# A change to a kernel

A Trainium2 kernel in raw Bass. Each change is traced through the code before it is run; then its result is given, and at the end why.

## The inputs

From the reference program:

~~~python
D_MODEL = 2048
BATCH = 1
SEQ = 256
DEPTH = 2
DEC_BATCH = 8
DEC_SEQ = 1
PAST_LEN = 2048
PAGE_SIZE = 128
N_A_LAYERS = DEPTH // 2
N_B_LAYERS = DEPTH - N_A_LAYERS
RMS_EPS = 1e-6
D_POOL = D_MODEL
POOL_WINDOWS = (2, 4, 8, 16)
N_POOL_GROUPS = len(POOL_WINDOWS)
POOL_GROUP_DIM = D_POOL // N_POOL_GROUPS
POOL_STATE = max(POOL_WINDOWS) - 1
HEAD_DIM = 128
DIL_PATTERNS = ((128, 1), (512, 4), (2048, 16))
N_DIL_GROUPS = len(DIL_PATTERNS)
HEADS_PER_GROUP = D_MODEL // 256
N_KV_HEADS = HEADS_PER_GROUP // 2
KV_DIM = N_KV_HEADS * HEAD_DIM
DIL_BLOCK = 128
MAX_WINDOW = max(w for w, _ in DIL_PATTERNS)
N_MEM = 256
MEM_HEADS = 4
MEM_HEAD_DIM = 128
MEM_DIM = MEM_HEADS * MEM_HEAD_DIM
D_FF = -(-8 * D_MODEL // (3 * 256)) * 256
kernel_name = 'yoco_pool_dilated_mem_decoder_step'
~~~

The reference program's inputs, by name, type and shape:

~~~text
x_prompt: float32 [1, 256, 2048]
x_sample: float32 [8, 1, 2048]
mem_prompt: float32 [1, 256, 2048]
state_pool: float32 [1, 8, 15, 2048]
cache_win_k: float32 [8, 2048, 4, 128]
cache_win_v: float32 [8, 2048, 4, 128]
cache_mem_k: float32 [2, 8, 256, 4, 128]
cache_mem_v: float32 [2, 8, 256, 4, 128]
norm_mix: float32 [2, 2048]
norm_mem_q: float32 [2, 2048]
norm_mem_kv: float32 [2, 2048]
norm_ffn: float32 [2, 2048]
pool_w_in: float32 [1, 2048, 2048]
pool_w_group: float32 [1, 4, 512, 512]
pool_scale: float32 [1, 2048]
pool_w_out: float32 [1, 2048, 2048]
norm_kv: float32 [2048]
w_k_shared: float32 [2048, 512]
w_v_shared: float32 [2048, 512]
dil_w_q: float32 [1, 2048, 3072]
dil_w_o: float32 [1, 1024, 2048]
mem_w_q: float32 [2, 2048, 512]
mem_w_k: float32 [2, 2048, 512]
mem_w_v: float32 [2, 2048, 512]
mem_w_o: float32 [2, 512, 2048]
ffn_w_gate: float32 [2, 2048, 5632]
ffn_w_up: float32 [2, 2048, 5632]
ffn_w_down: float32 [2, 5632, 2048]
norm_final: float32 [2048]
~~~

## The kernel

This version passes the check below. Parts that the changes do not touch are left out, as marked.

~~~python
from contextlib import ExitStack
import numpy as np
import concourse.bass as bass
from concourse import mybir
F32 = mybir.dt.float32
F32R = mybir.dt.float32r
ALU = mybir.AluOpType
ACT = mybir.ActivationFunctionType
AX = mybir.AxisListType
P = 128
D = 2048
DC = D // P
TP = 256
TS = 8
T = TP + TS
FF = 5632
FC = FF // P
MEMD = 512
NH_MEM = 4
KVH = 4
# ... lines 21 to 23 left out
PAST = 2048
WIN_KEYS = 128
NST = 15
# ... lines 27 to 30 left out
NSPLIT = 4
PARTS = (16, 16, 12)
GAIN = {"memkv": (0, 16), "mix": (32, 48), "memq": (64, 80), "ffn": (96, 112), "kv": (128,), "final": (144,),
        "scale": (160,)}
PHASES = [
    ("memload", 0, 4),
# ... lines 37 to 46 stand in the diff
    ("y", 0, 6),
]
N0, G0 = {}, {}
_n = _g = 0
for _name, _nb, _ni in PHASES:
    N0[_name], G0[_name] = _n, _g
# ... lines 53 to 55 left out
TURN0, _t = {}, 0
for _name, _nb, _ni in PHASES:
    if _nb == 0:
        TURN0[_name] = _t
        _t += _ni
CACHED = [(("mem", 0), 7), (("mem", 1), 8), (("x", 0), 4), (("x", 1), 1), (("x", 2), 3), (("state", 0), 2)]
for _l in range(2):
    CACHED += [((f"mk{_l}", i), s) for i, s in enumerate((9, 10, 5, 9))]
    CACHED += [((f"mv{_l}", i), s) for i, s in enumerate((0, 1, 2, 9))]
    if _l == 0:
        CACHED += [(("dk", b), (b - 1) % 5 if b else 6) for b in range(TS)]
        CACHED += [(("dv", b), (b + 7) % 5) for b in range(TS)]
# ... lines 68 to 71 left out
    CACHED_LAND[_k] = _c[_s]
H0 = {"p": 0, "z": 8, "m0": 16, "f0": 21, "dil": 43, "m1": 52, "f1": 57}
GEN = {"memkv0": 0, "mix0": 1, "memq0": 2, "ffn0": 3, "kv": 4, "mix1": 5, "memq1": 6, "ffn1": 7}
E0 = {"m0": 0, "dil": NH_MEM + 2, "m1": NH_MEM + 2 + NH + 2}
SC0 = {"m0": 0, "dil": TS, "m1": 2 * TS}
VU0 = {"m0": 0, "dil": TS, "m1": 2 * TS}
# ... lines 78 to 83 stand in the diff
    ctx = ExitStack()
    with ctx:
        def sb(name, shape, dt=F32):
            return ctx.enter_context(nc.sbuf_tensor(name, shape, dt))
        def sem(name):
            return ctx.enter_context(nc.semaphore(name))
# ... lines 90 to 103 left out
        att = sb("att", [P, 16 * T])
# ... lines 105 to 107 left out
        KT = kv_flat[:, 0:KVH * T].rearrange("p (h t) -> p h t", h=KVH)
        V = kv_flat[:, KVH * T:KVH * T + 2 * MEMD].rearrange("p (c k) -> p c k", c=2)
        mask = sb("mask", [P, NG, 2 * P])
        ident = sb("ident", [P, P])
        ones = sb("ones", [P, P])
        gains = sb("gains", [P, 176])
        R = sb("R", [P, T])
        Rc = sb("Rc", [P, 3])
# ... lines 116 to 118 left out
        tmp = sb("tmp", [P, 2360])
# ... lines 120 to 131 left out
        upF = tmp[:, 4 * T:6 * T].rearrange("p (m t) -> p m t", m=2)
        UP = TP + 16
        U, Ta, Tb = (tmp[:, i * 2 * UP:(i + 1) * 2 * UP].rearrange("p (m t) -> p m t", m=2) for i in range(3))
        wsum = tmp[:, 6 * UP:6 * UP + 128].rearrange("p (m b) -> p m b", m=DC)
        ut = tmp[:, 6 * UP + 128:6 * UP + 128 + DC * 23].rearrange("p (m t) -> p m t", m=DC)
        usm = tmp[:, 2200:2216].rearrange("p (m b) -> p m b", m=2)
        us2 = tmp[:, 2216:2232].rearrange("p (m b) -> p m b", m=2)
        invc = tmp[:, 2232:2296].rearrange("p (g t) -> p g t", g=4)
        stage = att[:, 0:1024]
        stage2 = att[:, 1024:2048]
        stage_m = tmp[:, 0:1024]
# ... lines 143 to 149 stand in the diff
        Pm = tmp[:, 0:1024].rearrange("p (a q j) -> p a q j", a=2, q=2)
        PTm = tmp[:, 1024:1536].rearrange("p (k t) -> p k t", k=2)
        PsD = tmp[:, 0:774].rearrange("p (b g j) -> p b g j", b=2, g=NG)
        PsDf = tmp[:, 0:774].rearrange("p (b j) -> p b j", b=2)
        PTzD = tmp[:, 776:1544].rearrange("p (g b k h) -> p g b k h", g=NG, b=TS, k=KVH)
# ... lines 155 to 160 stand in the diff
        PsM = sq[:, :, 0:TP]
        acc = ctx.enter_context(nc.psum_tensor("acc", [P, 4, 512], F32))
        ab = ctx.enter_context(nc.psum_tensor("ab", [P, 4, 512], F32))
        ident_in, gains_in, mask_in = sem("ident_in"), sem("gains_in"), sem("mask_in")
        raw_in = [sem(f"raw_in{i}") for i in range(NSPLIT)]
        hi_ready, lo_ready = sem("hi_ready"), sem("lo_ready")
        half_used = sem("half_used")
        turned = sem("turned")
        acc_free = sem("acc_free")
        high_ready, low_ready = sem("high_ready"), sem("low_ready")
        xs_ready = sem("xs_ready")
        h_ready = sem("h_ready")
        ssq_ready, stat_ready, std_ready = sem("ssq_ready"), sem("stat_ready"), sem("std_ready")
        silu_ready = sem("silu_ready")
        zeros_ready = sem("zeros_ready")
        s_ready, s_free = sem("s_ready"), sem("s_free")
        nb_ready, e_ready, p_ready = sem("nb_ready"), sem("e_ready"), sem("p_ready")
        t_ready, pt_ready = sem("t_ready"), sem("pt_ready")
        o_ready, os_ready = sem("o_ready"), sem("os_ready")
        scored = sem("scored")
        kt_ready, kt_free = sem("kt_ready"), sem("kt_free")
        qz_ready = sem("qz_ready")
        v_used = sem("v_used")
        cached_in = [sem(f"cached_in{i}") for i in range(11)]
        y_ready = sem("y_ready")
        y_out = [sem("y_out0"), sem("y_out1")]
        rms_ready = sem("rms_ready")
# ... lines 188 to 193 stand in the diff
            seen = {}
            def following(eng, which):
                seen[which.name] = seen.get(which.name, 0) + 1
                eng.wait_ge(which, seen[which.name])
            return following
        def kcols(w, k0, nk, c0, nco):
            return w[k0 * P:(k0 + nk) * P, c0:c0 + nco].rearrange("(k p) c -> p k c", p=P)
        def pair_block(w, j, i):
            return kcols(w, 8 * i, 8, 256 * j, 256)
        def quad_block(w, i, k0=0):
            return kcols(w, k0, 4, 512 * i, 512)
        def weight_source(n):
# ... lines 206 to 209 left out
            if name[:4] == "memv":
                return kcols(a["mem_w_v"][int(name[4])], 4 * i, 4, 0, 512)
            if name == "win":
                return pair_block(a["pool_w_in"][0], i // 2, i % 2)
            if name == "grp":
                return a["pool_w_group"][0, i].rearrange("(k p) c -> p k c", p=P)
            if name == "wout":
                return pair_block(a["pool_w_out"][0], i // 2, i % 2)
            if name[:2] == "mq":
                return pair_block(a["mem_w_q"][int(name[2])], i // 2, i % 2)
            if name[:2] == "mo":
                return quad_block(a["mem_w_o"][int(name[2])], i)
# ... lines 222 to 228 stand in the diff
            if name == "do":
                return kcols(a["dil_w_o"][0], 0, 8, 256 * i, 256)
            layer, kind, part = int(name[1]), name[2], int(name[3])
            f0 = sum(PARTS[:part])
            if kind == "g":
                w = a["ffn_w_gate"] if i % 4 < 2 else a["ffn_w_up"]
                return kcols(w[layer], 8 * (i % 2), 8, (f0 + 2 * (i // 4)) * P, 256)
            if part < 2:
                return kcols(a["ffn_w_down"][layer], f0 + 8 * (i % 2), 8, 256 * (i // 2), 256)
            return kcols(a["ffn_w_down"][layer], f0 + 4 * (i % 3), 4, 512 * (i // 3), 512)
# ... lines 239 to 256 left out
        def load_cached(eng, key):
# ... lines 258 to 266 left out
            elif kind == "x":
                eng.dma_start(cached(key)[0:TS, :], a["x_sample"][:, 0, :]).then_inc(done, 16)
            elif kind == "state":
                eng.dma_start(cached(key)[0:TS * NST, :], a["state_pool"][0].rearrange("b t c -> (b t) c")).then_inc(done, 16)
# ... lines 271 to 274 left out
            else:
                src = a["cache_win_k" if kind == "dk" else "cache_win_v"][i].rearrange("t h d -> t (h d)")
                for g, d in enumerate(DILS):
                    rows = src[PAST - WIN_KEYS * d:PAST, :].rearrange("(p q) c -> p q c", q=d)[:, 0, :]
                    eng.dma_start(cached(key, g), rows).then_inc(done, 16)
        def cached_landed(eng, key):
            eng.wait_ge(cached_in[CACHED_SLOT[key]], CACHED_LAND[key])
        def landed(eng, n, more=0):
            eng.wait_ge(raw_in[n % NSPLIT], more * 4 + 16 * (n // NSPLIT + 1))
        xg = xs_flat[:, 0:DC * T].rearrange("p (m t) -> p m t", m=DC)
        def output_item(k):
            c, j = divmod(k, 2)
            rows, dst = (P, raw[:, c, :]) if c < 2 else (TS, att[0:TS, 0:D])
            g = G0["y"] + k
            banks = ab if c == 1 else acc
# ... lines 290 to 293 left out
        def _(eng):
            def load_block(n):
# ... lines 296 to 298 left out
                eng.dma_start(raw_as(n % NSPLIT, src.shape[1]), src).then_inc(raw_in[n % NSPLIT], 16)
            def loop_blocks(name, turns, per, source):
                with eng.Fori(0, turns) as i:
                    for j in range(per):
# ... lines 303 to 305 left out
                        eng.dma_start(raw_as(n % NSPLIT, src.shape[1]), src).then_inc(raw_in[n % NSPLIT], 16)
# ... lines 307 to 315 left out
            eng.dma_start(ident[:, :], a["c_ident"]).then_inc(ident_in, 16)
# ... lines 317 to 347 left out
        def _(eng):
# ... lines 349 to 353 left out
            def upto(n):
                while at[0] <= min(n, NBLOCKS - 1):
                    hi(at[0])
                    at[0] += 1
            def root(k, width=T, cols=0):
                eng.wait_ge(stat_ready, k)
                if width:
                    last = nc.scalar.activation(std[:, 0:width], ab[:, 3, 0:width], ACT.Sqrt, bias=eps[:, :], scale=1.0 / D)
                if cols:
                    last = nc.scalar.activation(stdc[:, 0:2], ab[:, 3, 300:302], ACT.Sqrt, bias=eps[:, :], scale=1.0 / D)
                if cols == 3:
                    last = nc.scalar.activation(stdc[0:TS, 2:3], ab[0:TS, 3, 302:303], ACT.Sqrt, bias=eps[0:TS, :],
                                                scale=1.0 / D)
                last.then_inc(std_ready, 1)
            def softmax_exp(parts):
                following(eng, nb_ready)
                for out, in_, b, d in parts:
# ... lines 371 to 376 stand in the diff
            def memory_keys_turned(l, b):
                eng.wait_ge(kt_ready, KT0[f"m{l}"] + b + 1)
                src = ab[:, 0:2, :] if b < 4 else acc[:, 2 * (G0[f"mq{l}"] % 2):2 * (G0[f"mq{l}"] % 2) + 2, :]
                nc.scalar.copy(KTm(b).rearrange("p h j -> p (h j)"), src.rearrange("p b c -> p (b c)")).then_inc(kt_free, 1)
            def memory_queries(l):
# ... lines 382 to 385 left out
                root(STAT[f"memq{l}"])
# ... lines 387 to 411 left out
            def ffn(l):
                for part in range(3):
                    n, g, turns = N0[f"f{l}g{part}"], G0[f"f{l}g{part}"], PARTS[part] // 2
                    def turn(i):
# ... lines 416 to 420 left out
                        eng.wait_ge(acc_free, 2 * i + (g + 1))
# ... lines 422 to 440 left out
            eng.wait_ge(acc_free, G0["xload"] + 1)
# ... lines 442 to 453 left out
            for gi in range(4):
                upto(N0["grp"] + gi + 2)
                for j in range(2):
                    g = G0["grp"] + 2 * gi + j
                    eng.wait_ge(half_used, 2 * (N0["grp"] + gi) + 1 + j)
                    eng.wait_ge(h_ready, 8 + (2 * gi - 1 + j if gi else 0))
                    eng.wait_ge(acc_free, g)
                    for m in range(2):
                        c = GAIN["scale"][0] + 4 * gi + 2 * j + m
                        last = nc.scalar.activation(zF[:, j, m, :], acc[:, 2 * (g % 2) + m, 0:T], ACT.Copy, scale=gains[:, c:c + 1])
                    last.then_inc(acc_free, 1)
            memory_queries(0)
# ... lines 466 to 482 stand in the diff
            def dil_keys(b):
                if b == 2:
                    eng.wait_ge(s_ready, NH_MEM + NH)
                if b >= 4:
                    eng.wait_ge(scored, SC0["dil"] + b - 3)
                nc.scalar.copy(KTb(b)[:, :, P].rearrange("p (g k) -> p g k", g=NG),
                               KT[:, :, TP + b].rearrange("p (o k) -> p o k", o=1).to_broadcast([P, NG, KVH]))
                for part in range(2):
                    g = gk + 2 * b + part
                    eng.wait_ge(turned, TURN0["dk"] + 2 * b + part + 1)
# ... lines 493 to 514 left out
            for k in range(1, 6, 2):
                eng.wait_ge(turned, TURN0["y"] + k + 1)
                if k == 1:
                    eng.wait_ge(rms_ready, 1)
                rows, dst, src, r = output_item(k)
                nc.scalar.activation(dst, src, ACT.Copy, scale=r).then_inc(y_out[1], 1)
        @block.tensor
        def _(eng):
# ... lines 523 to 527 left out
            def item_free(g, more=0):
                if g >= 2:
                    eng.wait_ge(acc_free, more + (g - 1))
# ... lines 531 to 536 left out
            def xtile(k, width=T):
                return xs[:, k, 0, 0:width], xs[:, k, 1, 0:width]
            def htile(k, width=T):
                h, k = (hA, k) if k < 8 else (hB, k - 8)
                return h[:, k, 0, 0:width], h[:, k, 1, 0:width]
            def xs_wait(gen):
                return lambda k: eng.wait_ge(xs_ready, 16 * GEN[gen] + k + 1)
            def h_wait(base):
                return lambda k: eng.wait_ge(h_ready, base + k // 2 + 1) if k % 2 == 0 else None
            def pair_item(n, g, nb, tile, ready=None, nmore=0, gmore=0, width=T, after_first=None, halves=None):
                item_free(g, gmore)
                for i in range(nb):
                    block_ready(n + i, nmore)
                    for k in range(8):
                        if ready is not None:
                            ready(8 * i + k)
                        for m in range(2):
                            last = products(acc[:, 2 * (g % 2) + m, 0:width], (n + i) % NSPLIT, k * 256 + m * P,
                                            tile(8 * i + k, width), i == k == 0, i == nb - 1 and k == 7)
                        if k % 4 == 3:
                            last.then_inc(half_used, 1)
                            if halves is not None and 2 * i + k // 4 in halves:
                                halves[2 * i + k // 4]()
                    if i == 0 and after_first is not None:
                        after_first()
            def pair_phase(name, items, nb, tile, ready=None, width=T, after_first=None):
                for j in range(items):
                    pair_item(N0[name] + nb * j, G0[name] + j, nb, tile, ready if j == 0 else None, width=width,
                              after_first=after_first if j == 0 else None)
# ... lines 566 to 583 left out
            def value_phase(name, samples, tile=None):
                n, g = N0[name], G0[name]
                item_free(g)
                if samples:
                    item_free(g + 1)
                for i in range(4):
                    block_ready(n + i)
                    s = (n + i) % NSPLIT
                    for c in range(3 if samples else 2):
                        out, t0, tn = (acc[:, 2 * (g % 2) + c, :], c * P, P) if c < 2 else (acc[0:TS, 2 * ((g + 1) % 2), :], TP, TS)
                        for k in range(4):
                            x_hi, x_lo = (part[:, t0:t0 + tn] for part in (tile or xtile)(4 * i + k))
                            w_hi, w_lo = whi[:, s, k * 512:(k + 1) * 512], wlo[:, s, k * 512:(k + 1) * 512]
                            mm(out, x_hi, w_hi, start=i == k == 0, stop=False)
                            mm(out, x_hi, w_lo, start=False, stop=False)
# ... lines 599 to 604 stand in the diff
                    last = nc.tensor.transpose(acc[0:rows, 2 * (g % 2) + j // 4, (j % 4) * P:(j % 4) * P + n],
                                               src, ident[0:src.shape[0], 0:src.shape[0]])
                last.then_inc(turned, 1)
            def statistics(k, width=T, cols=0):
                eng.wait_ge(ssq_ready, k)
                for m in range(2 if width else 0):
                    last = mm(ab[:, 3, 0:width], ones[:, :], ssq[:, m, 0:width], start=m == 0, stop=m == 1)
                for c in range(cols):
                    tn = P if c < 2 else TS
                    for m in range(2):
                        last = mm(ab[0:tn, 3, 300 + c:301 + c], ssq[:, m, c * P:c * P + tn], ones[:, 0:1],
                                  start=m == 0, stop=m == 1)
                last.then_inc(stat_ready, 1)
            def mem_attention(l):
# ... lines 619 to 621 left out
                def scores(h):
                    eng.wait_ge(acc_free, g + h // 2 + 1)
# ... lines 624 to 646 left out
                def turn_keys(b):
                    key = (f"mk{l}", b // 2)
                    cached_landed(eng, key)
                    if b == 4:
                        eng.wait_ge(acc_free, g + 1)
                    elif b:
                        eng.wait_ge(kt_free, k0 + b)
                    rows = cached(key).rearrange("p (b k c) -> p b k c", b=2, k=2)
# ... lines 655 to 660 left out
                def sample_scores(q):
                    eng.wait_ge(qz_ready, l + 1)
                    eng.wait_ge(kt_free, k0 + TS)
# ... lines 664 to 675 left out
                def sample_values(q, between=None):
# ... lines 677 to 679 left out
                    for k in range(2):
                        for h in range(NH_MEM):
                            for b in range(4 * q, 4 * q + 4):
                                rows = cached((f"mv{l}", b // 2)).rearrange("p (b k c) -> p b k c", b=2, k=2)
# ... lines 684 to 690 left out
                def turn_outputs(q):
                    following(eng, os_ready)
                    nc.tensor.transpose(ab[:, q, TP:TP + P], Os[:, q, :], ident[:, :]).then_inc(t_ready, 1)
                pair_item(n, g, 2, xtile, xs_wait(f"memq{l}"), after_first=lambda: statistics(STAT[f"memq{l}"]),
                          halves={b: lambda b=b: turn_keys(b) for b in range(4)})
                pair_item(n + 2, g + 1, 2, xtile,
                          halves={0: lambda: (scores(0), scores(1)), 1: lambda: turn_keys(4),
# ... lines 698 to 710 left out
                weigh(3)
                sample_values(0)
                turn_samples(1)
                sample_values(1, lambda: turn_outputs(0))
                turn_outputs(1)
            hd = H0["dil"]
# ... lines 717 to 723 stand in the diff
                       start=True, stop=True)
                for g in range(NG):
                    last = mm(ab[:, 2, g * P:(g + 1) * P], qd[:, a_, g, hh, 0:P], KT[:, kv, 0:P], start=True, stop=True)
                last.then_inc(s_ready, 1)
            def dil_turn(h):
                following(eng, p_ready)
                if h:
                    eng.wait_ge(h_ready, hd + h)
                for j, c in enumerate((TP, 0, P)):
                    last = nc.tensor.transpose(ab[:, 3, j * P:(j + 1) * P], Pn[:, c:c + P], ident[:, :])
                last.then_inc(t_ready, 1)
            def dil_out(h):
# ... lines 736 to 738 left out
                mm(ab[:, 3, P:TP], V[:, 1, v], PT[:, TP:TP + P], start=False, stop=True).then_inc(o_ready, 1)
# ... lines 740 to 745 left out
            def dil_sample_scores(q):
                eng.wait_ge(acc_free, gk + 8 * q + 8)
# ... lines 748 to 779 left out
            def dil_turn_outputs(q):
                following(eng, os_ready)
                nc.tensor.transpose(acc[:, q, 0:P], Os[:, q, :], ident[:, :]).then_inc(t_ready, 1)
# ... lines 783 to 814 left out
            pair_item(N0["memk0"], G0["memk0"], 2, xtile, xs_wait("memkv0"), width=TP)
            statistics(STAT["mem"], TP, 2)
            pair_item(N0["memk0"] + 2, G0["memk0"] + 1, 2, xtile, width=TP)
            def memory_keys_out(l):
                eng.wait_ge(acc_free, G0[f"memk{l}"] + 2)
# ... lines 820 to 823 left out
            pair_phase("memk1", 2, 2, htile, lambda k: eng.wait_ge(low_ready, k // 2 + 1), TP)
            for c in range(3):
                cached_landed(eng, ("x", c))
                rows = cached(("x", c))
# ... lines 828 to 831 left out
                else:
                    item_free(G0["xt"] + 4)
                    for m in range(DC):
                        last = nc.tensor.transpose(acc[:, 2 * ((G0["xt"] + 4) % 2), TS * m:TS * (m + 1)],
                                                   rows[0:TS, m * P:(m + 1) * P], ident[0:TS, 0:TS])
                    last.then_inc(turned, 1)
            cached_landed(eng, ("state", 0))
            for j in range(2):
                turn_item(G0["st"] + j, [(P, m, TS * NST, cached(("state", 0))[0:TS * NST, (8 * j + m) * P:(8 * j + m + 1) * P])
                                         for m in range(8)])
            value_phase("memv1", False, htile)
            memory_keys_out(1)
# ... lines 844 to 852 stand in the diff
                    turns = PARTS[part] // 2
                    if part == 0:
                        pair_item(N0[g_], G0[g_], 2, xtile, xs_wait(f"ffn{l}"), after_first=lambda: statistics(STAT[f"ffn{l}"]))
                        pair_item(N0[g_] + 2, G0[g_] + 1, 2, xtile)
                        with eng.Fori(1, turns) as i:
                            for j in range(2):
                                pair_item(N0[g_] + 2 * j, G0[g_] + j, 2, xtile, nmore=4 * i, gmore=2 * i)
                    else:
                        pair_loop(g_, turns, 2, xtile)
                    base = H0[f"f{l}"] + sum(PARTS[:part]) // 2
                    if part < 2:
                        pair_loop(d_, 4, 2, htile, h_wait(base))
                    else:
                        for q in range(4):
                            quad_item(N0[d_] + 3 * q, G0[d_] + 2 * q, 3, htile, h_wait(base) if q == 0 else None)
            def mem_layer(l):
                mem_attention(l)
                eng.wait_ge(h_ready, H0[f"m{l}"] + 5)
                for i in range(4):
# ... lines 872 to 889 stand in the diff
            eng.wait_ge(h_ready, hd + NH + 1)
            pair_phase("do", 8, 1, htile)
            mem_layer(1)
            for k in range(6):
                c, j = divmod(k, 2)
                g = G0["y"] + k
                eng.wait_ge(y_ready, 4 * j + 4)
                if k == 3:
                    statistics(STAT["final"], 0, 3)
                if k < 2:
                    item_free(g)
                elif k == 3:
                    eng.wait_ge(std_ready, STAT["final"])
                elif k > 3:
                    eng.wait_ge(y_out[k % 2], 1)
                rows, t0 = (P, c * P) if c < 2 else (TS, TP)
# ... lines 906 to 908 left out
                last.then_inc(turned, 1)
        @block.vector
        def _(eng):
# ... lines 912 to 918 left out
            def upto(n):
                while at[0] <= min(n, NBLOCKS - 1):
                    lo(at[0])
                    at[0] += 1
            def block_used(n, more=0, half=2):
                eng.wait_ge(half_used, more * 2 + (2 * n + half))
            def banks(g, width=T):
                return acc[:, 2 * (g % 2):2 * (g % 2) + 2, 0:width]
            def columns(g):
                return acc[:, 2 * (g % 2):2 * (g % 2) + 2, :].rearrange("p b (s c) -> p (b s) c", c=P)
            def twice(ap):
                return ap.rearrange("p (o t) -> p o t", o=1).to_broadcast([P, 2, ap.shape[1]])
            def rms(k, width=T, cols=0, signal=None):
                eng.wait_ge(std_ready, k)
                if width:
                    v.reciprocal(R[:, 0:width], std[:, 0:width])
                if cols:
                    v.reciprocal(Rc[:, 0:2], stdc[:, 0:2])
                if cols == 3:
                    last = v.reciprocal(Rc[0:TS, 2:3], stdc[0:TS, 2:3])
                    if signal is not None:
                        last.then_inc(signal, 1)
                eng.drain()
            def split_x(gain, m0, width=T):
# ... lines 943 to 947 left out
                for m in (m0, m0 + 1):
                    v.scalar_tensor_tensor(out=dst(m, 1), in0=x[:, m, 0:width], scalar=gains[:, gain + m:gain + m + 1],
                                           in1=dst(m, 0).bitcast(F32), op0=ALU.mult, op1=ALU.subtract).then_inc(xs_ready, 1)
            def add_x(g, m0, gain=None):
                dst = x[:, m0:m0 + 2, :]
                v.tensor_tensor(dst, banks(g), dst, ALU.add).then_inc(acc_free, 1)
# ... lines 954 to 965 left out
            def stage_item(g, k, rows, width=2 * 512):
                dst = (stage_u, stage2, stage_m, stage_u)[k]
                flat = acc[0:rows, 2 * (g % 2):2 * (g % 2) + 2, :].rearrange("p b c -> p (b c)")
                v.tensor_copy(dst[0:rows, 0:width], flat[:, 0:width]).then_inc(acc_free, 1)
            v.memset(ones[:, :], 1.0)
            v.memset(eps[:, :], EPS)
            v.memset(ab[:, :, :], 0.0).then_inc(zeros_ready, 1)
            for c in range(2):
                for j in range(2):
                    eng.wait_ge(turned, TURN0["memload"] + 2 * c + j + 1)
                    v.tensor_copy(x[:, 8 * j:8 * j + 8, c * P:(c + 1) * P], columns(G0["memload"] + 2 * c + j)).then_inc(acc_free, 1)
            eng.wait_ge(turned, TURN0["xload"] + 1)
            v.tensor_copy(gains[:, :], acc[:, 2 * (G0["xload"] % 2), 0:176]).then_inc(acc_free, 1)
# ... lines 979 to 985 left out
            def memory_keys(l, ahead):
                for j in range(2):
                    block_used(N0[f"memk{l}"] + 2 * j + 1)
                    g = G0[f"memk{l}"] + j
                    v.tensor_tensor(mKT[:, l, 2 * j:2 * j + 2, :], banks(g, TP), twice(R[:, 0:TP]), ALU.mult).then_inc(acc_free, 1)
                    upto(ahead + 2 * j if l == 0 else ahead + 1)
            def memory_values(l):
# ... lines 993 to 996 left out
                last.then_inc(acc_free, 1)
                eng.wait_ge(turned, TURN0[f"memkt{l}"] + 1)
# ... lines 999 to 1004 left out
            for c in range(3):
                for j in range(2 if c < 2 else 1):
                    g = G0["xt"] + 2 * c + j
                    eng.wait_ge(turned, TURN0["xt"] + 2 * c + j + 1)
                    if c < 2:
                        v.tensor_copy(x[:, 8 * j:8 * j + 8, c * P:(c + 1) * P], columns(g)).then_inc(acc_free, 1)
                    else:
                        v.tensor_copy(x[:, :, TP:T], acc[:, 2 * (g % 2), 0:P].rearrange("p (m b) -> p m b", b=TS)).then_inc(acc_free, 1)
            upto(N0["memv1"] + 2)
            for j in range(2):
                g = G0["st"] + j
                eng.wait_ge(turned, TURN0["st"] + j + 1)
                for q in range(2):
                    w = 2 << (2 * j + q)
                    rows = columns(g)[:, 4 * q:4 * q + 4, 0:TS * NST].rearrange("p s (b t) -> p s b t", t=NST)
                    last = v.tensor_reduce(wsum[:, 8 * j + 4 * q:8 * j + 4 * q + 4, :], rows[:, :, :, NST - (w - 1):NST],
                                           AX.X, ALU.add)
                last.then_inc(acc_free, 1)
# ... lines 1023 to 1030 left out
            for j in range(8):
# ... lines 1032 to 1040 left out
                gi = j // 2
# ... lines 1042 to 1044 left out
                v.tensor_tensor(usm, b[:, :, TP:T], twice(R[:, TP:T]), ALU.mult).then_inc(acc_free, 1)
# ... lines 1046 to 1049 left out
                for i in range(gi + 1):
                    dst, first = (Ta, Tb)[i % 2], 2 * step - 1
# ... lines 1052 to 1065 left out
            for gi in range(4):
                upto(N0["grp"] + gi + 2)
                for j in range(2):
                    block_used(N0["grp"] + gi)
                    eng.wait_ge(acc_free, G0["grp"] + 2 * gi + j + 1)
                    h, t = (hA, 4 * gi + 2 * j) if gi < 2 else (hB, 4 * gi + 2 * j - 8)
                    split_h(h, slice(t, t + 2), zF[:, j])
# ... lines 1073 to 1080 stand in the diff
                block_used(n + 1)
                add_x(G0["wout"] + j, 2 * j, GAIN["memq"][0])
            def maxima(parts):
                for in_, c, ax in parts:
                    v.tensor_reduce(small[:, c + 8:c + 9], in_, ax, ALU.max)
                eng.drain()
                for i, (_, c, _) in enumerate(parts):
                    last = v.tensor_scalar(small[:, c:c + 1], small[:, c + 8:c + 9], -SCALE, None, ALU.mult)
                    if i == len(parts) - 1:
# ... lines 1090 to 1105 left out
            def mem_attention(l):
# ... lines 1107 to 1109 left out
                def queries(j):
                    block_used(n + 2 * j + 1)
                    v.tensor_tensor(qm[:, 2 * j:2 * j + 2, :], banks(g + j), twice(R[:, :]), ALU.mult).then_inc(acc_free, 1)
# ... lines 1113 to 1121 left out
                def head_turned():
                    following(eng, t_ready)
                    v.tensor_copy(PTm[:, :, :].rearrange("p k t -> p (k t)"), ab[:, 2, :]).then_inc(pt_ready, 1)
# ... lines 1125 to 1130 left out
                def samples_probabilities(q):
                    inverses(16 + q, 1)
                    v.tensor_scalar(PsM[:, q, :], PsM[:, q, :], small[:, 28 + q:29 + q], None, ALU.mult).then_inc(p_ready, 1)
# ... lines 1134 to 1140 left out
                def samples_rows(q):
                    eng.wait_ge(v_used, VU0[f"m{l}"] + 4 * q + 4)
                    v.tensor_copy(Os[:, q, :], acc[:, 2 * ((g + 1) % 2) + q, 0:P]).then_inc(os_ready, 1)
# ... lines 1144 to 1185 left out
                samples_out(ab[:, 1, TP:TP + P], NH_MEM, 1).then_inc(h_ready, 1)
# ... lines 1187 to 1194 left out
            def ffn(l, gain):
                for part in range(3):
                    n, g, turns = N0[f"f{l}g{part}"], G0[f"f{l}g{part}"], PARTS[part] // 2
                    e0 = 22 * l + sum(PARTS[:part]) // 2
                    def turn(i, h, t):
                        first = part == 0 and isinstance(i, int)
# ... lines 1201 to 1205 left out
                        v.tensor_tensor(gateF, banks(g), twice(R[:, :]), ALU.mult).then_inc(acc_free, 1)
# ... lines 1207 to 1212 left out
                        v.tensor_tensor(upF, banks(g + 1), siluF, ALU.mult).then_inc(acc_free, 1)
# ... lines 1214 to 1217 left out
                    first = 0
                    if part == 0:
                        turn(0, hA, slice(0, 2))
                        first = 1
# ... lines 1222 to 1225 left out
                    if part < 2:
                        nd, gd = N0[f"f{l}d{part}"], G0[f"f{l}d{part}"]
                        with eng.Fori(0, 4) as i:
                            for j in range(2):
# ... lines 1230 to 1233 left out
                                v.tensor_tensor(dst, banks(gd + j), dst, ALU.add).then_inc(acc_free, 1)
                        eng.drain()
                        at[0] = nd + 18
                    else:
                        at[0] = n + 4 * turns + 2
                        nd = N0[f"f{l}d2"]
                        for q in range(4):
                            upto(nd + 3 * q + 4)
                            for j in range(2):
                                block_used(nd + 3 * q + 2, half=1 + j)
                                add_x(G0[f"f{l}d2"] + 2 * q + j, 4 * q + 2 * j, gain)
            mem_layer(0)
            ffn(0, GAIN["kv"][0])
            n = N0["ksh"]
# ... lines 1248 to 1270 stand in the diff
                following(eng, s_ready)
                S1 = S[:, 0:768].rearrange("p (g j) -> p g j", g=NG)
                S0 = S[:, 768:1152].rearrange("p (g j) -> p g j", g=NG)
                v.tensor_tensor(S1, ab[:, 0:2, :].rearrange("p b (g j) -> p (b g) j", j=TP)[:, 0:NG, :], mask[:, :, :], ALU.add)
                v.tensor_tensor(S0, ab[:, 2, 0:384].rearrange("p (g j) -> p g j", g=NG), mask[:, :, P:2 * P], ALU.add).then_inc(s_free, 1)
# ... lines 1276 to 1288 left out
            def dil_turned():
                following(eng, t_ready)
                v.tensor_copy(PT[:, :], ab[:, 3, 0:384]).then_inc(pt_ready, 1)
# ... lines 1292 to 1296 left out
            for hp in range(4):
                for j in range(6):
                    n, g = N0["dq"] + 6 * hp + j, G0["dq"] + 3 * hp + j // 2
                    upto(n + 2)
                    if j % 2:
                        block_used(n)
                        dst = qd[:, hp % 2, j // 2]
                        v.tensor_tensor(dst, banks(g), twice(R[:, :]), ALU.mult).then_inc(acc_free, 1)
# ... lines 1305 to 1311 left out
            def dil_samples_probabilities(q):
                inverses(16 + q, 1)
                v.tensor_scalar(PsDf[:, q, :], PsDf[:, q, :], small[:, 28 + q:29 + q], None, ALU.mult).then_inc(p_ready, 1)
# ... lines 1315 to 1323 left out
            def dil_samples_rows(q):
                eng.wait_ge(v_used, VU0["dil"] + 4 * q + 4)
                v.scalar_tensor_tensor(out=Os[:, q, :], in0=Vrep[:, q, :], scalar=small[:, 8 + q:9 + q],
                                       in1=ab[:, (3, 0)[q], 0:P], op0=ALU.mult, op1=ALU.add).then_inc(os_ready, 1)
# ... lines 1328 to 1342 left out
            eng.wait_ge(vrep_in, 16 * TS)
# ... lines 1344 to 1351 left out
            samples_out(acc[:, 1, 0:P], NH, 1).then_inc(h_ready, 1)
# ... lines 1353 to 1361 left out
            for k in range(0, 6, 2):
                eng.wait_ge(turned, TURN0["y"] + k + 1)
                rows, dst, src, r = output_item(k)
                v.tensor_scalar(dst, src, r, None, ALU.mult).then_inc(y_out[0], 1)
        @block.gpsimd
        def _(eng):
# ... lines 1368 to 1379 left out
            def taken(g):
                eng.wait_ge(acc_free, g + 1)
            def by_item(g):
                return lambda j: taken(g + j)
            def load_memory_rows(l):
# ... lines 1385 to 1391 left out
                eng.wait_ge(kt_ready, KT0[f"m{l}"] + TS)
# ... lines 1393 to 1418 left out
            squares(lambda j: taken(G0["xt"] + 4))
            eng.dma_start(mem_v_p[0, 0].rearrange("(c p) h d -> p c (h d)", p=P), mV[:, 0, :, :]).then_inc(out_done, 16)
            eng.dma_start(mem_k_p[0, 0].rearrange("(c p) h d -> p c (h d)", p=P),
                          stage_u.rearrange("p (c k) -> p c k", c=2)).then_inc(stored[0], 16)
            taken(G0["memkt1"])
            eng.dma_start(mem_v_p[1, 0].rearrange("(c p) h d -> p c (h d)", p=P), mV[:, 1, :, :]).then_inc(out_done, 16)
# ... lines 1425 to 1431 stand in the diff
            eng.dma_start(pool_s[0, :, 0:NST - 1, :], a["state_pool"][0, :, 1:NST, :]).then_inc(out_done, 16)
            load_first_keys(0)
            squares(by_item(G0["wout"]))
# ... lines 1435 to 1448 stand in the diff
                r = 32 * (b % 4)
                dst = Vrep[r:r + NH, b // 4, :]
                src = v_s[b, 0].rearrange("k (o d) -> k o d", o=1).to_broadcast([KVH, 2, P])
                eng.dma_start(dst, src).then_inc(vrep_in, 16)
            eng.wait_ge(half_used, 2 * N0["do"])
            for i, (key, _) in enumerate(later):
                if i >= 5:
                    kind, b = later[i - 5][0]
                    if kind == "dk":
                        eng.wait_ge(turned, TURN0["dk"] + 2 * (b + 1))
# ... lines 1459 to 1466 left out
            eng.wait_ge(out_done, 16 * 4)
            eng.wait_ge(stored[0], STORED[4])
            eng.wait_ge(stored[1], STORED[5])
            eng.wait_ge(vs_done, 16)
# ... lines 1471 to 1498 left out
~~~

## The check

Each version is built for the chip and then run in the instruction-level simulator with its race detector on. The run must end, and the outputs must be finite and agree with the reference within bounds. A version can fail by a data race, a semaphore race, a deadlock, NaN or inf, wrong values, a read of memory that it has not written, or a refusal by the build. The simulator fills memory that was never written with NaN and refuses most reads of bytes that still belong to an earlier tile.

## Change 1, to the kernel above

~~~diff
--- before.py
+++ after.py
@@ -37,10 +37,10 @@
     ("xload", 0, 1),
     ("memk0", 4, 2), ("memv0", 4, 1), ("memkt0", 0, 1),
     ("memk1", 4, 2), ("xt", 0, 5), ("st", 0, 2), ("memv1", 4, 1), ("memkt1", 0, 1),
-    ("win", 16, 8), ("grp", 4, 8), ("ut", 0, 2), ("wout", 16, 8),
+    ("win", 16, 8), ("grp", 4, 8), ("wout", 16, 8),
     ("mq0", 4, 2), ("mo0", 4, 8),
     ("f0g0", 32, 16), ("f0d0", 16, 8), ("f0g1", 32, 16), ("f0d1", 16, 8), ("f0g2", 24, 12), ("f0d2", 12, 8),
-    ("ksh", 4, 2), ("vsh", 4, 2), ("kt", 0, 2),
+    ("ksh", 4, 2), ("vsh", 4, 2),
     ("dq", 24, 12), ("dk", 0, 16), ("do", 8, 8),
     ("mq1", 4, 2), ("mo1", 4, 8),
     ("f1g0", 32, 16), ("f1d0", 16, 8), ("f1g1", 32, 16), ("f1d1", 16, 8), ("f1g2", 24, 12), ("f1d2", 12, 8),
@@ -78,6 +78,7 @@
 KT0 = {"m0": 0, "m1": TS}
 STORED = [16, 16, 48, 48, 64, 64]
 GAINS_IN = 16 * 7
+SIDE = {"ut": 0, "kt": 2, "vt": 4}
 STAT = {"mem": 1, "mix0": 2, "memq0": 3, "ffn0": 4, "kv": 5, "memq1": 6, "ffn1": 7, "final": 8}
 def trunk(nc, a, o):
     (y_p, y_s, pool_p, pool_s, wk_p, wv_p, k_s, v_s, mem_k_p, mem_v_p) = o
@@ -143,7 +144,7 @@
         stage_u = kv_flat[:, 0:1024]
         zF = tmp[:, 0:4 * T].rearrange("p (j m t) -> p j m t", j=2, m=2)
         gain_rows = att[:, 2048:2304]
-        Vsm = att[0:TS, 2304:2816]
+        VT = att[:, 2048:2048 + 4 * T].rearrange("p (h t) -> p h t", h=KVH)
         S = tmp[:, 0:1152]
         Pn = tmp[:, 1152:1536]
         PT = tmp[:, 1536:1920]
@@ -155,6 +156,7 @@
         PTzM = tmp[:, 1808:2064].rearrange("p (k b h c) -> p k b h c", k=2, b=TS, h=NH_MEM)
         Os = tmp[:, 1552:1808].rearrange("p (b d) -> p b d", b=2)
         Vrep = tmp[:, 2064:2320].rearrange("p (b d) -> p b d", b=2)
+        Vsm = tmp[0:TS, 1552:2064]
         std = sb("std", [P, T])
         stdc = sb("stdc", [P, 3])
         sq = sb("sq", [P, 2, T])
@@ -188,6 +190,7 @@
         y_stored = sem("y_stored")
         stored = [sem("stored0"), sem("stored1")]
         out_done = sem("out_done")
+        side_turned, side_free = sem("side_turned"), sem("side_free")
         vs_done = sem("vs_done")
         vrep_in = sem("vrep_in")
         def counter():
@@ -222,7 +225,7 @@
             if name == "ksh":
                 return pair_block(a["w_k_shared"], i // 2, i % 2)
             if name == "vsh":
-                return kcols(a["w_v_shared"], 4 * i, 4, 0, 512)
+                return pair_block(a["w_v_shared"], i // 2, i % 2)
             if name == "dq":
                 hp, g = divmod(i // 2, NG)
                 return kcols(a["dil_w_q"][0], 8 * (i % 2), 8, (g * NH + 2 * hp) * P, 256)
@@ -371,6 +374,10 @@
                     last = nc.scalar.activation(out, in_, ACT.Exp, bias=small[:, b:b + 1], scale=SCALE,
                                                 accum_out=small[:, d:d + 1])
                 last.then_inc(e_ready, 1)
+            def side_copy(k, out):
+                eng.wait_ge(side_turned, k + 1)
+                rows, width = out.shape
+                nc.scalar.copy(out, ab[0:rows, 0:2, :].rearrange("p b c -> p (b c)")[:, 0:width]).then_inc(side_free, 1)
             def copy_item(g, out, in_):
                 eng.wait_ge(acc_free, g)
                 nc.scalar.copy(out, in_).then_inc(acc_free, 1)
@@ -466,17 +473,18 @@
             mem_attention(0)
             ffn(0)
             upto(N0["ksh"] + 2)
-            root(STAT["kv"], T, 3)
+            root(STAT["kv"])
+            upto(N0["vsh"] + 3)
+            side_copy(SIDE["kt"], stage)
+            side_copy(SIDE["kt"] + 1, stage2[0:TS, 0:MEMD])
             upto(N0["dq"] + 1)
-            for j, (rows, width) in enumerate(((P, 1024), (TS, 512))):
-                g = G0["kt"] + j
-                eng.wait_ge(turned, TURN0["kt"] + j + 1)
-                copy_item(g, (stage, stage2)[j][0:rows, 0:width],
-                          acc[0:rows, 2 * (g % 2):2 * (g % 2) + 2, :].rearrange("p b c -> p (b c)")[:, 0:width])
             dil = [(S[:, 0:768], S[:, 0:768], 0, 4), (S[:, 768:1152], S[:, 768:1152], 1, 5)]
             for hp in range(4):
                 for j in range(6):
                     upto(N0["dq"] + 6 * hp + j + 2)
+                    if hp == 0 and j == 1:
+                        side_copy(SIDE["vt"], V.rearrange("p c k -> p (c k)"))
+                        side_copy(SIDE["vt"] + 1, Vsm)
                     if hp and j in (0, 2):
                         softmax_exp(dil)
             gk = G0["dk"]
@@ -599,6 +607,13 @@
                             last = mm(out, x_lo, w_hi, start=False, stop=i == 3 and k == 3)
                         if c == 0 or c == (2 if samples else 1):
                             last.then_inc(half_used, 1)
+            def side_turn(k, parts):
+                if k:
+                    eng.wait_ge(side_free, k)
+                for rows, j, n, src in parts:
+                    last = nc.tensor.transpose(ab[0:rows, j // 4, (j % 4) * P:(j % 4) * P + n],
+                                               src, ident[0:src.shape[0], 0:src.shape[0]])
+                last.then_inc(side_turned, 1)
             def turn_item(g, parts):
                 item_free(g)
                 for rows, j, n, src in parts:
@@ -717,7 +732,9 @@
             def dil_scores(h):
                 a_, hh, kv = (h // 2) % 2, h % 2, h // 2
                 eng.wait_ge(acc_free, G0["dq"] + 3 * (h // 2) + 3)
-                if h:
+                if h == 0:
+                    eng.wait_ge(side_free, SIDE["vt"] + 2)
+                else:
                     eng.wait_ge(s_free, h)
                 for g in range(NG):
                     mm(ab[:, g // 2, (g % 2) * TP:(g % 2 + 1) * TP], qd[:, a_, g, hh, P:TP], KT[:, kv, 0:TP],
@@ -844,9 +861,12 @@
             pair_phase("win", 8, 2, xtile, xs_wait("mix0"), after_first=lambda: statistics(STAT["mix0"]))
             for gi in range(4):
                 quad_item(N0["grp"] + gi, G0["grp"] + 2 * gi, 1, lambda k, gi=gi: htile(4 * gi + k), h_wait(2 * gi))
-            for j in range(2):
-                turn_item(G0["ut"] + j, [(23, m, P, ut[:, 8 * j + m, :]) for m in range(8)])
-            pair_phase("wout", 8, 2, htile, h_wait(H0["z"]))
+            def new_rows(j):
+                return [(23, m, P, ut[:, 8 * j + m, :]) for m in range(8)]
+            for j in range(8):
+                pair_item(N0["wout"] + 2 * j, G0["wout"] + j, 2, htile, h_wait(H0["z"]) if j == 0 else None,
+                          halves={0: lambda: side_turn(SIDE["ut"], new_rows(0)), 1: lambda: side_turn(SIDE["ut"] + 1, new_rows(1))}
+                          if j == 0 else None)
             def ffn(l):
                 for part in range(3):
                     g_, d_ = f"f{l}g{part}", f"f{l}d{part}"
@@ -872,18 +892,24 @@
                     quad_item(N0[f"mo{l}"] + i, G0[f"mo{l}"] + 2 * i, 1, htile, None)
                 ffn(l)
             mem_layer(0)
-            pair_phase("ksh", 2, 2, xtile, xs_wait("kv"), after_first=lambda: statistics(STAT["kv"], T, 3))
-            value_phase("vsh", True)
-            eng.wait_ge(acc_free, G0["ksh"] + 2)
-            turn_item(G0["kt"], [(P, 4 * c + h, P, KT[:, h, c * P:(c + 1) * P]) for c in range(2) for h in range(KVH)])
-            turn_item(G0["kt"] + 1, [(TS, h, P, KT[:, h, TP:T]) for h in range(KVH)])
+            pair_phase("ksh", 2, 2, xtile, xs_wait("kv"), after_first=lambda: statistics(STAT["kv"]))
+            def turn_shared(k, of, g):
+                eng.wait_ge(acc_free, g + 2)
+                side_turn(SIDE[k], [(P, 4 * c + h, P, of[:, h, c * P:(c + 1) * P]) for c in range(2) for h in range(KVH)])
+            def turn_shared_samples(k, of):
+                side_turn(SIDE[k] + 1, [(TS, h, P, of[:, h, TP:T]) for h in range(KVH)])
+            keys = {0: lambda: turn_shared("kt", KT, G0["ksh"]), 1: lambda: turn_shared_samples("kt", KT)}
+            values = {0: lambda: turn_shared("vt", VT, G0["vsh"]), 2: lambda: turn_shared_samples("vt", VT)}
+            pair_item(N0["vsh"], G0["vsh"], 2, xtile)
+            pair_item(N0["vsh"] + 2, G0["vsh"] + 1, 2, xtile, halves=keys)
             steps = [lambda h: dil_scores(h), lambda h: dil_scores(h + 1), lambda h: dil_turn(h), lambda h: dil_out(h),
                      lambda h: dil_turn(h + 1), lambda h: dil_out(h + 1)]
             for hp in range(4):
                 for g in range(NG):
                     n, gi = N0["dq"] + 6 * hp + 2 * g, G0["dq"] + 3 * hp + g
                     first = (lambda hp=hp, g=g: steps[2 * g](2 * hp - 2)) if hp else None
-                    pair_item(n, gi, 2, xtile, xs_wait("mix1") if hp == g == 0 else None, after_first=first)
+                    pair_item(n, gi, 2, xtile, xs_wait("mix1") if hp == g == 0 else None, after_first=first,
+                              halves=values if hp == g == 0 else None)
                     if hp:
                         steps[2 * g + 1](2 * hp - 2)
             dil_last()
@@ -1073,8 +1099,9 @@
             eng.drain()
             eng.wait_ge(stored[0], STORED[0])
             for j in range(2):
-                eng.wait_ge(turned, TURN0["ut"] + j + 1)
-                stage_item(G0["ut"] + j, 2 + j, 23)
+                eng.wait_ge(side_turned, SIDE["ut"] + j + 1)
+                v.tensor_copy((stage_m, stage_u)[j][0:23, :],
+                              ab[0:23, 0:2, :].rearrange("p b c -> p (b c)")).then_inc(side_free, 1)
             for j in range(8):
                 n = N0["wout"] + 2 * j
                 upto(n + 3)
@@ -1248,23 +1275,20 @@
             for j in range(2):
                 upto(n + 2 * j + 2)
                 if j == 0:
-                    rms(STAT["kv"], T, 3)
+                    rms(STAT["kv"])
                 upto(n + 2 * j + 3)
                 block_used(n + 2 * j + 1)
                 v.tensor_tensor(KT[:, 2 * j:2 * j + 2, :], banks(G0["ksh"] + j), twice(R[:, :]), ALU.mult).then_inc(acc_free, 1)
             v.memset(Vrep, 0.0)
+            for j in range(2):
+                upto(N0["vsh"] + 2 * j + 3)
+                block_used(N0["vsh"] + 2 * j + 1)
+                v.tensor_tensor(VT[:, 2 * j:2 * j + 2, :], banks(G0["vsh"] + j), twice(R[:, :]), ALU.mult).then_inc(acc_free, 1)
             upto(N0["dq"] + 1)
-            block_used(N0["vsh"] + 3)
-            g = G0["vsh"]
-            for c in range(2):
-                last = v.tensor_scalar(V[:, c, :], acc[:, 2 * (g % 2) + c, :], Rc[:, c:c + 1], None, ALU.mult)
-            last.then_inc(acc_free, 1)
-            v.tensor_scalar(Vsm, acc[0:TS, 2 * ((g + 1) % 2), :], Rc[0:TS, 2:3], None, ALU.mult).then_inc(acc_free, 1)
             for m in range(0, DC, 2):
                 split_x(GAIN["mix"][1], m)
             eng.wait_ge(stored[0], STORED[4])
             eng.wait_ge(stored[1], STORED[5])
-            eng.wait_ge(vs_done, 16)
             v.memset(QzD, 0.0)
             eng.drain()
             def dil_max(h):
@@ -1425,7 +1449,7 @@
             eng.dma_start(mem_k_p[1, 0].rearrange("(c p) h d -> p c (h d)", p=P),
                           stage2.rearrange("p (c k) -> p c k", c=2)).then_inc(stored[1], 16)
             for j in range(2):
-                taken(G0["ut"] + j)
+                eng.wait_ge(side_free, SIDE["ut"] + j + 1)
                 src, cols = (stage_m, stage_u)[j], slice(1024 * j, 1024 * (j + 1))
                 eng.dma_start(pool_p[0, 0, :, cols], src[0:NST, :]).then_inc(stored[j], 16)
                 eng.dma_start(pool_s[0, :, NST - 1, cols], src[NST:NST + TS, :]).then_inc(stored[j], 16)
@@ -1435,14 +1459,15 @@
             load_memory_rows(0)
             squares(by_item(G0["mo0"]))
             squares(by_item(G0["f0d2"]))
-            taken(G0["vsh"] + 1)
-            eng.dma_start(v_s.rearrange("b t h d -> (b t) (h d)"), Vsm).then_inc(vs_done, 16)
-            eng.dma_start(wv_p[0].rearrange("(c p) h d -> p c (h d)", p=P), V[:, :, :]).then_inc(out_done, 16)
-            taken(G0["kt"])
+            eng.wait_ge(side_free, SIDE["kt"] + 1)
             eng.dma_start(wk_p[0].rearrange("(c p) h d -> p c (h d)", p=P),
                           stage.rearrange("p (c k) -> p c k", c=2)).then_inc(stored[0], 16)
-            taken(G0["kt"] + 1)
+            eng.wait_ge(side_free, SIDE["kt"] + 2)
             eng.dma_start(k_s.rearrange("b t h d -> (b t) (h d)"), stage2[0:TS, 0:MEMD]).then_inc(stored[1], 16)
+            eng.wait_ge(side_free, SIDE["vt"] + 1)
+            eng.dma_start(wv_p[0].rearrange("(c p) h d -> p c (h d)", p=P), V[:, :, :]).then_inc(out_done, 16)
+            eng.wait_ge(side_free, SIDE["vt"] + 2)
+            eng.dma_start(v_s.rearrange("b t h d -> (b t) (h d)"), Vsm).then_inc(vs_done, 16)
             load_cached(eng, ("dk", 0))
             eng.wait_ge(vs_done, 16)
             for b in range(TS):
~~~

### Trace

1. The diff, hunk by hunk.
- PHASES loses `ut` and `kt`. `vsh` stays (4, 2). Later G0 and TURN0 values shift.
- `SIDE = {"ut": 0, "kt": 2, "vt": 4}` numbers six side transposes.
- `Vsm` moves from `att[0:TS, 2304:2816]` to `tmp[0:TS, 1552:2064]`. `VT` is new at att columns 2048:3104.
- Semaphores `side_turned` and `side_free` are new.
- `vsh` weights become pair blocks.
- Scalar: `side_copy` from ab banks 0 and 1, used for kt and vt. `root(STAT["kv"])` loses its columns.
- Tensor: `side_turn` writes ab banks 0 and 1. `dil_scores(0)` waits for `side_free`. ut, kt and vt turns go into `halves`.
- Vector: ut copies from ab, `rms` without columns, VT written, V and Vsm writes removed, `wait_ge(vs_done, 16)` removed.
- Gpsimd: waits on `side_free`, with the stores reordered.

2. Bank parity. `ut` and `kt` each took two items, so every later g drops by 2 or 4 and `g % 2` is unchanged. TURN0 is recomputed by its loop, and the waiting sides use it. Closed.

3. ut on Tensor. `halves` 0 and 1 run after k=3 and k=7 of block wout+0. The first `ready` waits for h_ready 9, which Vector's `split_h` gives in the grp loop, after the win loop. The lines that write `ut` are left out; as part of the win loop they would precede this on the producing side. `side_turn(0)` has no wait, and `side_turn(1)` waits for side_free 1. Can this block? Vector's `upto(N0["grp"] + gi + 2)` at gi=3 reaches wout+1, so the first item has both blocks. Vector then waits for stored[0] >= 16 and side_turned 1, and copies. Scalar's grp loop reaches the same block. No cycle.

4. Who next writes ab banks 0 and 1? `turn_keys(0)` in the mq0 item has no kt_free wait. Its item passed `item_free`, acc_free >= g-1, which includes wout item 6. Vector frees that through `add_x` after both side copies. Ordered.

5. Stores for ut. Gpsimd waits for side_free 1, then 2, before reading `stage_m` and `stage_u`. stored[0] and stored[1] each go 16 -> 48, then 64 after the key rows, matching STORED. Vector makes side_free 1 and 2. Scalar makes 3 to 6, each after a side_turned which Tensor makes only behind the previous side_free. The increments form a chain, so no wait can be met by different ones.

6. Keys. Tensor at half 0 of block vsh+2 waits for acc_free >= G0ksh+2, so KT is complete. `j = 4*c + h` puts c in bank j//4 and h in column block j%4. Flattened, this is (c, h, d), which is what the `stage` DMA expects. Part two writes `ab[0:8, 0, 0:512]`, and `side_copy` reads width 512. Transposes write PSUM and Scalar reads it: both legal.

7. Deadlock around kt? Scalar finishes `upto(vsh+3)`, then waits for side_turned 3. Tensor needs block vsh+2, covered by Scalar and by Vector's j=0 `upto(vsh+3)`. side_turn(3) waits for side_free 3, which Scalar makes. Vector's j=1 `upto(vsh+5)` is dq+1 and needs Scalar's `upto(N0["dq"] + 1)`, right after the copies. These need Tensor only as far as half 1 of vsh+2. Closed.

8. Values. Vector writes VT after `block_used(vsh+1)` and `(vsh+3)`, scaled by R along tokens, which equals the old scaling by Rc per row. Tensor's `turn_shared("vt")` at half 0 of dq+0 waits for acc_free >= G0vsh+2. The second part at half 2 waits for side_free 5. Scalar at hp=0, j=1 has finished `upto(dq+3)`, whose slot was last used by vsh+3, and copies. No cycle.

9. Does anything overwrite VT before it is transposed? qd[:, 0, 0] is written after `block_used(dq+1)`, behind both halves; the Trainium skill's TensorE page has matmuls complete in program order. `v.memset(QzD, 0.0)` comes earlier with no wait for side_turned. The line that places QzD is left out, so this stays undecided.

10. V readers. `dil_scores(0)` waits for side_free 6 before Tensor reaches `dil_out`. That covers Scalar's V, and also frees ab banks 0 and 1. Closed.

11. Vsm's new home, columns 1552:2064 of tmp, partitions 0 to 7. Earlier contents: `upF` spans 1056:1584, used in ffn(0). Scalar's write follows side_turned 6, which follows Vector's VT writes, after ffn. Ordered. Vrep starts at 2064, so it does not touch. S is 0:1152 and Pn is 1152:1536, both clear.
`PT = tmp[:, 1536:1920]` overlaps columns 1552:1920.

12. Question: is Vsm's read finished before PT is written? The reader is the gpsimd DMA `eng.dma_start(v_s..., Vsm).then_inc(vs_done, 16)`. The writer is Vector's `v.tensor_copy(PT[:, :], ab[:, 3, 0:384])` in `dil_turned`, first for head 0 during hp=1. It waits for t_ready from Tensor. Tensor's `dil_turn(0)` waits for p_ready from Vector. `dil_scores(0)` waits for acc_free and side_free 6. Side_free 6 says Scalar wrote Vsm, not that the DMA read it. By the Trainium skill's DMA page, only the full completion count tells that the DMA is done, and here that is vs_done 16.

13. Who waits for vs_done? Gpsimd itself, before loading Vrep. Vector's wait was the deleted line. Does a chain lead from gpsimd back to Vector in time? Vector's `vrep_in` wait stands after all eight heads. stored[0] 64 and stored[1] 64 are incremented by the key DMAs, issued before the Vsm DMA, so they say nothing of it. The weight loads of the dq blocks are counted by raw_in on another queue. In the former version Vsm lay in att and did not touch PT, so a hidden wait for this pair had no purpose. Some Vector lines of the head loop are left out, but no printed edge covers the pair.

14. Distance in time: Vsm is written near dq block 1 and PT near block 8. The DMA will probably have read by then, so values may be right, yet nothing orders the two accesses and the race detector is on. Os (1552:1808) and PTzM come later; Os in the samples follows `vrep_in`, behind vs_done, so only PT is exposed.

15. Other spots. `stage` and `stage2` are guarded by the kept stored waits. out_done counts four stores as before. The `final` statistics still compute all three Rc columns. `zF` is read by Vector before the stage_m copy, with a drain between.

16. Ranking. The pair of step 12 is unordered on every schedule in the printed code: Vector's PT write against the DMA's read of Vsm at tmp columns 1552:1920, partitions 0 to 7. QzD over VT is only possible. Deadlock, counts and layouts close. The forecast is a data race reported in the dilated attention, at the first PT write.

Verdict before the run: it fails with a data race (chance of passing: 17 in 100).

### Result

The version failed with a data race.

~~~text
RaceCondition: Single-core race (core 0)
WRITE(tmp) without proper synchronization with prior op READ(tmp) that updates vs_done to 16, but this WRITE only waited on vs_done >= 0. The prior op is SDMA packets on SWDGE queue 0 (qPoolDynamic) engines 0,1,2,3,4,5,6,7 (#25 on engine 0).
Prior Instruction I-14925 :  PL DMACopy wait:S[side_free]>=6 out=[dt.float32@out_7_set:[[512, 8], [1, 512]]] in=[dt.float32@tmp_set+1552:[[2360, 8], [1, 512]]] queue=qPoolDynamic mode=Copy oob_is_err=True cce_op=AluOpType.bypass single_packet=False ant_dge_precooked=False  update:S[vs_done]+=16
Current Instruction I-13533 : DVE TensorCopy wait:S[t_ready]>=9 out=[dt.float32@tmp_set+1536:[[2360, 128], [1, 384]]] in=[dt.float32@ab_set+1536:[[2048, 128], [1, 384]]]  update:S[pt_ready]++1
~~~

## Trying a fix

Steps 12 and 13 found this pair: I-14925 reads Vsm (tmp from 1552), I-13533 writes PT (from 1536) having waited on vs_done >= 0. The deleted wait exposed it. Vector needs vs_done 16 before PT; `dil_turned` delays nothing earlier.

~~~diff
--- before.py
+++ after.py
@@ -1312,4 +1312,5 @@
                 last.then_inc(p_ready, 1)
             def dil_turned():
+                eng.wait_ge(vs_done, 16)
                 following(eng, t_ready)
                 v.tensor_copy(PT[:, :], ab[:, 3, 0:384]).then_inc(pt_ready, 1)
~~~

Every PT write now follows the full count of the only DMA that increments vs_done. That DMA needs side_free 6, which Scalar and Tensor give during hp=0, before Vector can reach head 0, so no cycle appears. Later Vector writes over these columns are covered as well. No space or count changes. What remains is a fault in the later phases, such as a store order in left-out lines, which the first message could have hidden. Chance of passing: 86 in 100.

The patched version passed the check.

The run confirms that a wait for `vs_done` 16 before the `PT` copy orders the pair, with no deadlock or further fault in the simulator; the patched version was not run on a chip. The patch cures the fault. Only the first call needs the wait, and what it gives up is the freedom of that copy to run before the `v_s` store ends. One wait ahead of Vector's `for hp in range(4):` loop would be another place; it was not run. That no other DMA increments `vs_done` holds for the printed lines.

## Why change 1 failed

The deciding rule is the one that step 12 takes from the Trainium skill's DMA page: only the full completion count shows that a DMA is finished. Before the change `Vsm` lay in `att`, away from `PT`, and Vector also waited for the store. A chip is exposed too: a late DMA would store probabilities in `v_s`, from which `Vrep` is then loaded.

The trace in hindsight. Steps 12 and 13 decided it, and they hold.

Step 9 left `QzD` over `VT` open because the placement of `QzD` is left out. The patched version keeps that code and passes, so the checker had no objection there; the message does not mention it. Step 13's remark that a hidden wait "had no purpose" was a guess about left-out lines, settled by the message for this pair. Step 14's "only PT is exposed" also leaned on left-out lines in the sample part.

To carry over. When a staging buffer read by an outgoing DMA moves into shared scratch, or a wait for that DMA's completion is deleted, list every later writer of the buffer's columns and find what orders each after the DMA's read, such as an edge from the DMA's full count. A semaphore that marks the staging copy as written does not free the buffer.
